# A change to a kernel

A Trainium2 kernel in raw Bass. Each change is traced through the code before it is run; then its result is given, and at the end why.

## The inputs

From the reference program:

~~~python
D_MODEL = 1024
BATCH = 1
SEQ = 512
DEPTH = 1
DEC_BATCH = 1
DEC_SEQ = 64
PAST_LEN = 512
CHUNK = 64
Q_BLOCK = 128
EPS = 1e-6
R_HEADS = 4
R_DK = 128
R_DV = 2 * R_DK
ROPE_BASE = 10000.0
D_HEADS = 4
D_DH = 128
D_DV = 2 * D_DH
R_QK_W = R_HEADS * R_DK
R_V_W = R_HEADS * R_DV
D_QK_W = D_HEADS * 2 * D_DH
D_V_W = D_HEADS * D_DV
SPLITS = (R_QK_W, R_QK_W, R_V_W, R_V_W, D_QK_W, D_QK_W, D_V_W, D_MODEL, D_MODEL)
SPLIT_POINTS = tuple(int(s) for s in np.cumsum(SPLITS)[:-1])
IN_W = int(sum(SPLITS))
N_GROUPS = 4
EXP_PER_GROUP = 4
N_EXPERTS = N_GROUPS * EXP_PER_GROUP
TOP_K = 2
D_FF = 512
kernel_name = "hybrid_retention_diffattn_hmoe_stream_step"
F32 = jnp.float32
_drawn_inputs = setup_inputs
def setup_inputs(seed: int = 0) -> dict:
    key = jax.random.key(seed)
    ks = jax.random.split(key, 32)
    nrm = lambda k, shape, scale: jax.random.normal(k, shape, F32) * scale
    gain = lambda k, shape: 1.0 + 0.02 * jax.random.normal(k, shape, F32)
    L = DEPTH
    return {
        "x_prompt": nrm(ks[0], (BATCH, SEQ, D_MODEL), 1.0),
        "x_sample": nrm(ks[1], (DEC_BATCH, DEC_SEQ, D_MODEL), 1.0),
        "cache_k": nrm(ks[2], (L, DEC_BATCH, PAST_LEN, D_HEADS, 2 * D_DH), 1.0),
        "cache_v": nrm(ks[3], (L, DEC_BATCH, PAST_LEN, D_HEADS, D_DV), 1.0),
        "state_ret": nrm(ks[4], (L, DEC_BATCH, R_HEADS, R_DK, R_DV), 1.0),
        "g_mix": gain(ks[5], (L, D_MODEL)),
        "w_in": nrm(ks[6], (L, D_MODEL, IN_W), D_MODEL ** -0.5),
        "g_q": gain(ks[7], (L, D_DH)),
        "g_k": gain(ks[8], (L, D_DH)),
        "lambda_q1": nrm(ks[9], (L, D_DH), 0.1),
        "lambda_k1": nrm(ks[10], (L, D_DH), 0.1),
        "lambda_q2": nrm(ks[11], (L, D_DH), 0.1),
        "lambda_k2": nrm(ks[12], (L, D_DH), 0.1),
        "g_ret": gain(ks[13], (L, R_DV)),
        "w_ret_o": nrm(ks[14], (L, R_V_W, D_MODEL), R_V_W ** -0.5),
        "g_sub": gain(ks[15], (L, D_DV)),
        "w_diff_o": nrm(ks[16], (L, D_V_W, D_MODEL), D_V_W ** -0.5),
        "w_out": nrm(ks[17], (L, D_MODEL, D_MODEL), D_MODEL ** -0.5),
        "g_ffn": gain(ks[18], (L, D_MODEL)),
        "w_group": nrm(ks[19], (L, D_MODEL, N_GROUPS), D_MODEL ** -0.5),
        "b_group": nrm(ks[20], (L, N_GROUPS), 0.01),
        "w_expert": nrm(ks[21], (L, D_MODEL, N_EXPERTS), D_MODEL ** -0.5),
        "b_expert": nrm(ks[22], (L, N_EXPERTS), 0.01),
        "w_gate": nrm(ks[23], (L, N_EXPERTS, D_MODEL, D_FF), D_MODEL ** -0.5),
        "w_up": nrm(ks[24], (L, N_EXPERTS, D_MODEL, D_FF), D_MODEL ** -0.5),
        "w_down": nrm(ks[25], (L, N_EXPERTS, D_FF, D_MODEL), D_FF ** -0.5),
    }
def setup_inputs(seed=0):
    import zlib
    import numpy as np
    out = dict(_drawn_inputs(seed))
    spreads = {}
    factors = {'g_k': 2.703,
     'g_ret': 2.899,
     'g_sub': 7.526,
     'b_group': 18.273,
     'b_expert': 16.227,
     'g_ffn': 3.097}
    for name, (base, spread) in spreads.items():
        noise = np.random.default_rng([zlib.crc32(name.encode()), seed]).standard_normal(out[name].shape)
        drawn = base * np.exp(spread * noise) if base else spread * noise
        out[name] = __import__('jax').numpy.asarray(drawn.astype(out[name].dtype))
    for name, factor in factors.items():
        out[name] = (out[name] * factor).astype(out[name].dtype)
    return out
~~~

## The kernel

This version passes the check below. Parts that the changes do not touch are left out, as marked.

~~~python
import math
import numpy as np
import concourse.bass as bass
from concourse import mybir
P = 128
D_MODEL = 1024
PROMPT = 512
SAMPLE = 64
PAST = 512
CHUNK = 64
TT = 5
PT = PROMPT // P
ROWS = TT * P
REAL = PROMPT + SAMPLE
EPS = 1e-6
H = 4
DK = 128
DV = 256
# ... lines 19 to 23 left out
CAP = TT * P
XW = D_MODEL + 32
# ... lines 26 to 41 left out
UNITS = H * TT
KEYS = PROMPT + PAST + SAMPLE
SC = DK ** -0.5
NEG = -1e30
HEAD_USES = 7
LAM_INIT = 0.8 - 0.6 * math.exp(0.0)
SINK = ROWS
SECTION = [("k", 4096, 0), ("k", 4608, 512), ("q", 3072, 0), ("q", 3584, 512), ("rq", 0, 0), ("rk", 512, 0),
# ... lines 50 to 53 left out
def shape_constants():
# ... lines 55 to 58 left out
    gen = np.concatenate([np.eye(P), (p[:, None] < p[None, :]), np.ones((P, P)), tok,
                          np.tile(CAP * e, (P, 1)), np.tile(NE - e, (P, 1)),
                          PAD + P * (e // EPG % 2) + p[:, None]], axis=1).astype(f)
    empty = np.zeros((2, P, XW), f)
    empty[:, :, D_MODEL] = SINK + np.arange(2 * P).reshape(2, P)
    inv = (f(1.0) / (f(10000.0) ** np.linspace(0.0, 1.0, DK // 2, dtype=f))).astype(f)
    ang = (tok.astype(f)[:, :, None] * inv[None, None, :]).astype(f).astype(np.float64)
    rot = np.stack([np.cos(ang), np.sin(ang), np.cos(ang) * SC, np.sin(ang) * SC], axis=1).astype(f)
    dec = np.zeros((P, H, P))
    inter = np.zeros((P, H, P))
    wk = np.zeros((P, TT, H))
    m, n = p[:, None], p[None, :]
    seen = (m // CHUNK) <= (n // CHUNK)
    for h, g in enumerate(GAMMA):
        apart = np.where((m // CHUNK) == (n // CHUNK), np.abs(n - m), n - m)
        dec[:, h] = np.where(seen, g ** np.where(seen, apart, 0).astype(np.float64), 0.0)
        inter[:, h] = g ** (p[None, :] + 1.0)
        for t in range(PT):
# ... lines 77 to 84 stand in the diff
    def __call__(self, ins):
        self.n += 1
        ins.then_inc(self.sem, 1)
        self.eng.wait_ge(self.sem, self.base + self.n)
def build(nc, a, o):
# ... lines 90 to 92 left out
    end = [0]
    def at(name, shape, dt, offset):
        size = (2 if dt == mybir.dt.bfloat16 else 4) * int(np.prod(shape[1:]))
        end[0] = offset + (size + 31) // 32 * 32
        assert end[0] <= nc.sbuf_top, (name, end[0])
        return nc.alloc_sbuf_tensor_at(name, shape, dt, offset=offset)
    def after(name, shape, dt):
        return at(name, shape, dt, end[0])
# ... lines 101 to 108 left out
    gen = after("gen", [P, 3 * P + TT + 3 * NE], f32)
# ... lines 110 to 118 left out
    end[0] = GSUB + 4 * (DV + 2 * DK)
# ... lines 120 to 130 left out
    X = end[0]
    stage_at = [X + 10240, X + 20480, X]
    stage = [at(f"stage{i}", [P, TT, COLS], f32, stage_at[i]) for i in range(3)]
    ring = stage[2]
    x_tok = at("x_tok", [P, TT, D_MODEL], f32, X + 30720)
    h_tok = after("h_tok", [P, 2, D_MODEL], f32)
    gmix = after("gmix", [P, D_MODEL], f32)
    sq_x = at("sq_x", [P, D_MODEL], f32, X + 98304)
    rot = at("rot", [P, 4, TT, DK // 2], f32, X + 77312)
    rot_tmp = after("rot_tmp", [P, 4, H, DK // 2], f32)
    sq_tmp = after("sq_tmp", [P, COLS], f32)
    od = at("od", [P, TT, D_MODEL], f32, X + 10240)
    k_tok = at("k_tok", [P, TT, DV], f32, X + 30720)
    kc_tok = after("kc_tok", [P, PT, DV], f32)
    q_tok = after("q_tok", [P, TT, DV], f32)
# ... lines 146 to 166 stand in the diff
    rqT = after("rqT", [P, ROWS], f32)
# ... lines 168 to 178 stand in the diff
    md, x2 = od, ro
    rows_out = at("rows_out", [P, TT, XW], f32, X + 9600)
    assert end[0] <= X + 30720
    lt = at("lt", [P, NR], f32, X + 38912)
# ... lines 183 to 226 left out
    ps = nc.alloc_psum_tensor("ps", [P, 8, COLS], f32)
    psf = ps[:, :, :].rearrange("p b c -> p (b c)")
    def scratch(name, rows, cols):
        return nc.dram_tensor(name, (rows, cols), f32, kind="Internal").ap()
# ... lines 231 to 238 left out
    def sem(name):
        return nc.alloc_semaphore(name)
# ... lines 241 to 247 left out
    act_step, dve_step, pool_step = sem("act_step"), sem("dve_step"), sem("pool_step")
    fold_ready, folded = sem("fold_ready"), sem("folded")
    z_ready, z_evacuated, z_staged = sem("z_ready"), sem("z_evacuated"), sem("z_staged")
# ... lines 251 to 259 stand in the diff
    rqk_in = [sem("rqk_in0"), sem("rqk_in1")]
    rv_in = [sem("rv_in0"), sem("rv_in1")]
    st_loaded = sem("st_loaded")
    s_ready, s_decayed, kw_ready, qint_ready = sem("s_ready"), sem("s_decayed"), sem("kw_ready"), sem("qint_ready")
# ... lines 264 to 313 left out
    def dense_hi(act, n):
# ... lines 315 to 319 left out
        nc.scalar.copy(hi_slots[dense_hi_at(n)], raw_slots[dense_raw(n)]).then_inc(hi_ready, 1)
    def dense_lo(dve, n):
        dve.wait_ge(hi_ready, n + 1)
        nc.vector.tensor_tensor(lo_slots[dense_raw(n)], raw_slots[dense_raw(n)], hi_slots[dense_hi_at(n)].bitcast(f32),
                                ALU.subtract).then_inc(lo_ready, 1)
    def split_hi(act, j, i, q):
# ... lines 326 to 333 left out
        nc.scalar.copy(hi_of(i, q), raw_of(i, q)).then_inc(hi_ready, 1)
# ... lines 335 to 338 left out
    def split_lo(dve, j, i, q):
        dve.wait_ge(hi_ready, number(j, i, q) + 1)
        nc.vector.tensor_tensor(lo_of(i, q), raw_of(i, q), hi_of(i, q).bitcast(f32),
                                ALU.subtract).then_inc(lo_ready, 1)
# ... lines 343 to 349 left out
    def wait_out(eng, x, t):
        if x < 4:
            wait_product(eng, p_ready, IN_CHUNKS, IN_CHUNKS + x, t)
        elif t != ORDER[-1]:
            eng.wait_ge(p_ready, 4 * (TT - 1) + 2 * ORDER.index(t) + x - 3)
# ... lines 355 to 358 left out
    def product(out, s_h, s_l, w_h, w_l, first, last):
        nc.tensor.matmul(out, s_h, w_h, start=first, stop=False)
        nc.tensor.matmul(out, s_l, w_h, start=False, stop=False)
        return nc.tensor.matmul(out, s_h, w_l, start=False, stop=last)
    HEAD_AT = {1: (0, 1), 2: (2, 3), 3: (4, 5), 4: (6,)}
    small = [("head", 0, k) for k in range(HEAD_USES)]
    for g_ in range(UNITS + TT * (H - 1)):
        if 1 <= g_ <= UNITS:
            small += [("mix", g_ - 1, k) for k in range(2 if (g_ - 1) % TT == PT else 1)]
        if g_ < UNITS - TT:
            small += [("head", g_ // TT + 1, k) for k in HEAD_AT.get(g_ % TT, ())]
        if g_ >= UNITS - 1 and g_ % TT == PT:
            small += [("ret", (g_ - UNITS + 1) // TT, k) for k in range(3)]
# ... lines 372 to 377 stand in the diff
        return (t + 1) * P if t < PT else PAST + SAMPLE
    def scores_view(g):
        t = g % TT
        if t < PT:
            return ps[:, 2:4, 0:unit_width(t)]
        return psf[:, 2 * COLS:2 * COLS + 2 * (PAST + SAMPLE)].rearrange("p (m c) -> p m c", m=2)
    def source_unit(s, t):
        return 2 * TT * s + 2 * (ORDER.index(t) if s == 4 else t)
# ... lines 386 to 390 left out
    def _(sp):
        def dense_load(n):
            if n == LAST:
                sp.wait_ge(state_stored, 32 * H)
# ... lines 395 to 405 left out
        sp.dma_start(gen[:, :], a["c_gen"]).then_inc(gen_in, 16)
# ... lines 407 to 411 left out
        for n in range(2, N0):
            dense_load(n)
            g = n - BPC * IN_CHUNKS
            if 0 <= g < NG:
                e = EPG * g
                sp.dma_start(x_slots[e * CAP:(e + EPG) * CAP, :].rearrange("(e c) x -> c e x", e=EPG)[0:P, :, :],
                             a["c_empty"][g % 2].unsqueeze(1).to_broadcast([P, EPG, XW])).then_inc(slots_empty, 16)
# ... lines 419 to 422 left out
        def expert_load(j, i, q, e, kind, part):
# ... lines 424 to 440 left out
            if kind == "w_down":
                src = w[e, part * 256:(part + 1) * 256, :].rearrange("(p k) c -> p k c", p=P)
                dst = raw_of(i, q).rearrange("p (k c) -> p k c", k=2)
            else:
                src = w[e, part * 512:(part + 1) * 512, :].rearrange("(p k) c -> p k c", p=P)
                dst = raw_of(i, q).rearrange("p (k c) -> p k c", k=4)
            sp.dma_start(dst, src).then_inc(full_of(i, q), 16)
# ... lines 448 to 470 left out
    def _(pool):
        own = Steps(pool, pool_step)
        dma = pool.dma_start
        pool.wait_ge(x_in[PT], 16)
        dma(rot[:, :, :, :], a["c_rot"].rearrange("p (a t c) -> p a t c", a=4, t=TT)).then_inc(rot_in, 16)
        dma(gq[:, :], a["g_q"][0].partition_broadcast(P)).then_inc(rot_in, 16)
        dma(gk[:, :], a["g_k"][0].partition_broadcast(P)).then_inc(rot_in, 16)
        dma(gret[:, :], a["g_ret"][0].partition_broadcast(P)).then_inc(rot_in, 16)
        dma(gsub[:, :], a["g_sub"][0].partition_broadcast(P)).then_inc(rot_in, 16)
        dma(r_bias[:, 0:NG], a["b_group"][0].partition_broadcast(P)).then_inc(rot_in, 16)
        dma(r_bias[:, NG:NG + NE], a["b_expert"][0].partition_broadcast(P)).then_inc(rot_in, 16)
        def load_keys(h):
            lo, up = h * DV, (h + 1) * DV
            dma(k_tok[:, 0:PT, :], tiles(z["k"], lo, up, 0, PT)).then_inc(kq_in, 16)
            dma(k_tok[0:SAMPLE, PT, :], z["k"][PROMPT:REAL, lo:up]).then_inc(kq_in, 16)
            dma(kc_tok[:, :, :], a["cache_k"][0, 0, :, h, :].rearrange("(t p) c -> p t c", p=P)).then_inc(kq_in, 16)
            dma(q_tok[:, :, :], tiles(z["q"], lo, up)).then_inc(kq_in, 16)
        def load_values(h):
# ... lines 489 to 496 stand in the diff
        def load_ret_values(h):
            dma(rv_tok[:, h % 2, :, :], tiles(z["rv"], h * DV, (h + 1) * DV)).then_inc(rv_in[h % 2], 16)
        def load_state(h):
            dma(st_in[:, :], a["state_ret"][0, 0, h]).then_inc(st_loaded, 16)
        def store_states(h):
            pool.wait_ge(state_evacuated, TT * (h + 1))
            dma(o["s_prompt"][h], st_out[:, 0, :]).then_inc(state_stored, 16)
            dma(o["s_sample"][h], st_out[:, 1, :]).then_inc(state_stored, 16)
        def load_gate(kind, half, i):
            c0 = half * COLS
            if kind == "x":
                dma(gate[i][:, 0:PT, :], tiles(a["x_prompt"][0], c0, c0 + COLS, 0, PT)).then_inc(gate_in[i], 16)
                dma(gate[i][0:SAMPLE, PT, :], a["x_sample"][0][:, c0:c0 + COLS]).then_inc(gate_in[i], 16)
            else:
                dma(gate[i][:, :, :], tiles(z[kind], c0, c0 + COLS)).then_inc(gate_in[i], 16)
        for c, (kind, _, c0) in enumerate(SECTION[0:PURE]):
            if c == PURE - 1:
                pool.wait_ge(tr_evacuated, small_n["head", 0, HEAD_USES - 1] + 1)
# ... lines 515 to 520 stand in the diff
                pool.wait_ge(z_evacuated, TT * (c + 1))
            if kind in "kv":
                dma(tiles(z[kind], c0, c0 + COLS, 0, PT), stage[c % 3][:, 0:PT, :]).then_inc(stage_stored[c % 3], 16)
                dma(z[kind][PROMPT:REAL, c0:c0 + COLS], stage[c % 3][0:SAMPLE, PT, :])\
                    .then_inc(stage_stored[c % 3], 16)
            else:
                dma(tiles(z[kind], c0, c0 + COLS), stage[c % 3][:, :, :]).then_inc(stage_stored[c % 3], 16)
            if c == 4:
                for s in range(3):
                    pool.wait_ge(stage_stored[s], stored(3, s))
# ... lines 531 to 537 stand in the diff
            h = g // TT
            if g < UNITS:
# ... lines 540 to 551 stand in the diff
                    c_ret = a["c_ret"]
                    load_ret_keys(0)
                    load_ret_keys(1)
                    dma(decay[:, :, :], c_ret[:, 0:H * P].rearrange("p (h c) -> p h c", h=H)).then_inc(ret_in, 16)
                    dma(inter[:, :, :], c_ret[:, H * P:2 * H * P].rearrange("p (h c) -> p h c", h=H))\
                        .then_inc(ret_in, 16)
                    dma(wk[:, :, :], c_ret[:, 2 * H * P:].rearrange("p (t h) -> p t h", h=H))\
                        .then_inc(ret_in, 16)
                if g == 16:
                    pool.wait_ge(av_ready, 15)
# ... lines 562 to 573 stand in the diff
                    pool.wait_ge(tr_evacuated, small_n["ret", h, 2] + 1)
                    load_ret_keys(h + 2)
                if t == 0 and h >= 1:
                    pool.wait_ge(state_evacuated, TT * h)
                    load_state(h)
                    if h + 1 < H:
                        load_ret_values(h + 1)
                    store_states(h - 1)
                if r == 17:
                    pool.wait_ge(kw_ready, H)
                    pool.wait_ge(tr_evacuated, small_n["ret", H - 1, 2] + 1)
# ... lines 585 to 587 left out
            kind, _, c0 = SECTION[c]
            pool.wait_ge(z_evacuated, u + 1)
            dma(z[kind][t * P:(t + 1) * P, c0:c0 + COLS], ring[:, t, :]).then_inc(ring_stored[t], 16)
        pool.wait_ge(state_evacuated, UNITS)
# ... lines 592 to 596 left out
        pool.wait_ge(ro_squared, UNITS)
        load_gate("gr", 0, 4)
        store_states(H - 1)
        dma(gffn[:, :], a["g_ffn"][0].partition_broadcast(P)).then_inc(router_in, 16)
        pool.wait_ge(src_ready, 2 * TT)
        dma(w_r[:, :, 0:NG], a["w_group"][0].rearrange("(k p) c -> p k c", p=P)).then_inc(router_in, 16)
        dma(gffn_col[:, :], a["g_ffn_col"]).then_inc(router_in, 16)
        dma(w_r[:, :, NG:NG + NE], a["w_expert"][0].rearrange("(k p) c -> p k c", p=P)).then_inc(router_in, 16)
# ... lines 605 to 619 left out
        def load_rows(j, i):
            if j == 0:
                dma(x_exp[i % 2][:, :], x_slots[CAP * EXPERT[i]:CAP * EXPERT[i] + P, :]).then_inc(x_loaded[i % 2], 16)
# ... lines 623 to 672 left out
    def _(act):
        own = Steps(act, act_step)
# ... lines 675 to 679 left out
        def lower_half(bank):
            nc.scalar.copy(fold[:, :], ps[SAMPLE:P, bank, :]).then_inc(fold_ready, 1)
# ... lines 682 to 736 left out
        def evacuate(key, pairs):
            act.wait_ge(tr_ready, small_n[key] + 1)
            for n, (dst, src) in enumerate(pairs):
                ins = nc.scalar.copy(dst, src)
                if n == len(pairs) - 1:
                    ins.then_inc(tr_evacuated, 1)
                else:
                    ins.then_inc(act_step, 1)
                    own.n += 1
        def head_part(h, k):
            hb, key = h % 2, ("head", h, k)
            bank = small_bank(key)
            if k < 6:
                m, part = divmod(k, 3)
                evacuate(key, [((kT[hb][:, m, 0:PROMPT], kT[hb][:, m, PROMPT:PROMPT + PAST],
                                 qT[hb][:, m, 0:PROMPT])[part], bank)])
            else:
                evacuate(key, [(kT[hb][:, :, PROMPT + PAST:KEYS],
                                bank[:, 0:2 * SAMPLE].rearrange("p (m c) -> p m c", m=2)),
                               (qT[hb][:, :, PROMPT:ROWS], bank[:, P:3 * P].rearrange("p (m c) -> p m c", m=2))])
# ... lines 757 to 766 stand in the diff
            evacuate(("ret", h, 0), [(rqT[:, 0:PROMPT], small_bank(("ret", h, 0)))])
            evacuate(("ret", h, 1), [(rkT[:, 0:PROMPT], small_bank(("ret", h, 1)))])
            bank = small_bank(("ret", h, 2))
            evacuate(("ret", h, 2), [(rqT[:, PROMPT:ROWS], bank[:, 0:P]), (rkT[:, PROMPT:ROWS], bank[:, P:2 * P])])
        def square_o(u):
# ... lines 772 to 775 left out
            nc.scalar.activation(sq_att[:, :], od[:, t, h * DV:(h + 1) * DV], ACT.Square,
# ... lines 777 to 791 left out
        def exps(t):
            rows = slice(0, P if t < PT else SAMPLE)
            act.wait_ge(top_ready, ORDER.index(t) + 1)
# ... lines 795 to 801 left out
        for c in range(PURE):
            kind = SECTION[c][0]
            for t in range(TT):
                if c == PURE - 1 and t == 1:
                    act.wait_ge(lam_dots, 1)
                    nc.scalar.activation(lam[:, 2:4], lam[:, 0:2], ACT.Exp).then_inc(lam_exps, 1)
# ... lines 808 to 811 left out
                        head_part(0, k)
                evacuate_z(c, t)
                if t in (1, 2):
# ... lines 815 to 820 stand in the diff
            if g >= 1:
                mixed_part(g - 1)
            act.wait_ge(max_ready, g + 1)
            width = unit_width(t)
            for m in range(2):
# ... lines 826 to 831 stand in the diff
                        act.wait_ge(z_staged, len(DVE_CHUNKS))
                    head_part(h + 1, k)
            if g == UNITS - 1:
# ... lines 835 to 840 left out
        for r in range(UNITS):
            h, t = divmod(r, TT)
            c = PURE + H + h
            if r == 0:
                mixed_part(UNITS - 1)
            if t == PT and h + 1 < H:
# ... lines 847 to 909 left out
        def act_hi(i, e):
            act.wait_ge(a_tr, e + 1)
            nc.scalar.copy(a_parts(i)[0], ps[:, 4, :].rearrange("p (k c) -> p k c", k=FK)).then_inc(ahi_ready, 1)
# ... lines 913 to 926 left out
        def step(j, i, last=False):
# ... lines 928 to 959 left out
    def _(dve):
        own = Steps(dve, dve_step)
        v = nc.vector
        roots = [0]
        def ask_root(src, count):
            roots[0] += 1
            v.tensor_scalar(stat[:, 1, :, :], src, 1.0 / count, EPS, ALU.mult, ALU.add).then_inc(ms_ready, 1)
# ... lines 967 to 969 left out
        def source_lo(s, t):
            for half in range(2):
# ... lines 972 to 974 left out
                hi = s_hi[:, ks, t * P:t * P + rows]
                lo = s_lo[:, ks, t * P:t * P + rows] if t < PT else s_hi[:, ks, t * P + rows:t * P + 2 * rows]
                v.tensor_tensor(lo, ps[:, source_bank(u), :].rearrange("p (k c) -> p k c", k=4)[:, :, 0:rows],
                                hi.bitcast(f32), ALU.subtract).then_inc(slo_ready, 1)
# ... lines 979 to 1016 left out
        def normed_heads(c):
# ... lines 1018 to 1020 left out
            rstd = stat[:, 3, :, :].rearrange("p t (h o) -> p (t h) o", o=1).to_broadcast([P, TT * H, DK])
            own(v.tensor_tensor(heads, heads, rstd, ALU.mult))
# ... lines 1023 to 1035 stand in the diff
                dve.wait_ge(z_staged, DVE_CHUNKS.index(c))
            if c == PURE - 1:
                lambdas()
            for t in range(TT):
# ... lines 1040 to 1046 left out
                if kind in ("rq", "rk"):
# ... lines 1048 to 1057 left out
                    v.tensor_tensor(x_a, rot_tmp[:, 0], rot_tmp[:, 1], ALU.subtract).then_inc(dve_step, 1)
                    own.n += 1
                    last = v.tensor_tensor(x_b, rot_tmp[:, 2], rot_tmp[:, 3], ALU.add)
# ... lines 1061 to 1069 left out
        def mixed(u):
            width = unit_width(u % TT)
            dve.wait_ge(exp_ready, 2 * (u + 1))
            p1, p2 = prob[:, 0, 0:width], prob[:, 1, 0:width]
            own(v.reciprocal(coef[:, u, :], sums[:, u, :]))
# ... lines 1075 to 1080 stand in the diff
                dve.wait_ge(stage_stored[s], stored(PURE - 1, s))
            dve.wait_ge(av_ready, u + 1)
            v.tensor_copy(od[:, t, h * DV:(h + 1) * DV], ps[:, 7, 0:DV]).then_inc(o_copied, 1)
# ... lines 1084 to 1093 stand in the diff
                sum_dense(c)
            if g >= 1:
                keep_o(g - 1)
        def head_norm(dst, t, gain):
            for h in range(H):
                part = dst[:, t, h * DV:(h + 1) * DV]
                ins = v.scalar_tensor_tensor(part, part, stat[:, 3, t, h:h + 1], gain[:, :], ALU.mult, ALU.mult)
                yield ins
        def norm_attention(t):
            for h, ins in enumerate(head_norm(od, t, gsub)):
                if h < H - 1:
# ... lines 1105 to 1108 left out
        def keep_state(r):
            h, t = divmod(r, TT)
            dve.wait_ge(state_ready, r + 1)
            if t == 0:
                ins = v.tensor_copy(state[:, :], ps[:, 4, 0:DV])
            elif t < PT:
# ... lines 1115 to 1118 left out
                ins = v.scalar_tensor_tensor(out, state[:, :], GAMMA[h] ** P, ps[:, 4, 0:DV], ALU.mult, ALU.add)
            else:
                dve.wait_ge(st_loaded, 16 * (h + 1))
# ... lines 1122 to 1127 stand in the diff
            c = PURE + H + h
            if t == 0:
                dve.wait_ge(tr_evacuated, small_n["ret", h, 2] + 1)
                v.tensor_tensor(q_int[:, 1:TT, :], rqT[:, P:ROWS].rearrange("p (t c) -> p t c", c=P),
# ... lines 1132 to 1134 left out
            v.tensor_tensor(sT[0:rows, r % 2, :], ps[0:rows, 2 + r % 2, 0:P], decay[0:rows, h, :], ALU.mult)\
# ... lines 1136 to 1144 left out
            if r == 2:
                dve.wait_ge(o_squared, UNITS)
                ask_root(stat[:, 0, :, :], DV)
            if r == 3:
                take_root()
                own(v.tensor_scalar(stat[:, 3, :, :], stat[:, 3, :, :], 1.0 - LAM_INIT, None, ALU.mult))
                dve.wait_ge(o_copied, UNITS)
# ... lines 1152 to 1158 left out
            v.tensor_copy(ro[:, t, h * DV:(h + 1) * DV], ps[:, 7, 0:DV]).then_inc(ro_copied, 1)
# ... lines 1160 to 1163 left out
        dve.wait_ge(ro_squared, UNITS)
        dve.wait_ge(ro_copied, UNITS)
# ... lines 1166 to 1232 left out
        def root_of_tile(t):
            rows = slice(0, P if t < PT else SAMPLE)
            dve.wait_ge(x2_rooted, ORDER.index(t) + 1)
            own(v.reciprocal(x2_rms[rows, 1, t:t + 1], x2_rms[rows, 0, t:t + 1]))
        def choose(t):
            rows = slice(0, P if t < PT else SAMPLE)
            rstd, got = x2_rms[rows, 1, t:t + 1], ps[:, 2, t * 2 * NR:(t + 1) * 2 * NR]
            dve.wait_ge(logits_ready, ORDER.index(t) + 1)
# ... lines 1241 to 1266 left out
        def place_rows(t):
            rows = slice(0, P if t < PT else SAMPLE)
            w_out = rows_out[rows, t, D_MODEL + 1:D_MODEL + 1 + NE]
            dve.wait_ge(exps_ready, ORDER.index(t) + 1)
# ... lines 1271 to 1275 left out
            dve.wait_ge(pos_ready, ORDER.index(t) + 1)
# ... lines 1277 to 1331 left out
        def x_parts(i, e):
            for half in range(2):
# ... lines 1334 to 1337 left out
                v.tensor_tensor(x_lo[:, part, :], ps[:, 5 + half, :].rearrange("p (k c) -> p k c", k=4),
                                x_hi[:, part, :].bitcast(f32), ALU.subtract).then_inc(xlo_ready, 1)
# ... lines 1340 to 1342 left out
        def act_lo(i, e):
            dve.wait_ge(ahi_ready, e + 1)
            v.tensor_tensor(a_parts(i)[1], ps[:, 4, :].rearrange("p (k c) -> p k c", k=FK),
                            a_parts(i)[0].bitcast(f32), ALU.subtract).then_inc(alo_ready, 1)
        def step(j, i, last=False):
# ... lines 1348 to 1357 left out
        before = own.n
# ... lines 1359 to 1379 left out
    def _(pe):
        mm, transpose = nc.tensor.matmul, nc.tensor.transpose
        def source(s, t, src):
            for half in range(2):
                u = source_unit(s, t) + half
                if u == 2 * TT:
                    pe.wait_ge(tr_evacuated, len(small))
# ... lines 1387 to 1393 left out
        def dense(s, c, t, ready, within=None):
# ... lines 1395 to 1403 left out
            bank, rows = ps[:, u % 2, :], slice(t * P, (t + 1) * P)
            for k in range(KC):
                half, kk = divmod(k, 4)
                n, cols = BPC * c + half, slice(kk * COLS, (kk + 1) * COLS)
# ... lines 1408 to 1410 left out
                if t < PT:
                    last = product(bank, s_hi[:, k, rows], s_lo[:, k, rows], w_h, w_l, k == 0, k == KC - 1)
                else:
                    mm(bank, s_hi[:, k, rows], w_h, start=k == 0, stop=False)
                    last = mm(bank, s_hi[:, k, rows], w_l, start=False, stop=k == KC - 1)
# ... lines 1416 to 1418 left out
                    route(within)
            if not ends:
                last.then_inc(ready, 1)
# ... lines 1422 to 1427 stand in the diff
                last = transpose(out(bank), src, ident[0:rows, 0:rows])
            last.then_inc(tr_ready, 1)
        def four(tile_of):
            return [(lambda bank, t=t: bank[:, t * P:(t + 1) * P], tile_of(t)) for t in range(PT)]
        def head_part(h, k):
            if k == 0:
                pe.wait_ge(kq_in, 64 * (h + 1))
            if k < 6:
                m, part = divmod(k, 3)
                cols = slice(m * DK, (m + 1) * DK)
# ... lines 1438 to 1443 left out
        def ret_part(h):
            pe.wait_ge(rqk_in[h % 2], 32 * (h // 2 + 1))
            for k, parts in enumerate(([(rq_tok, t) for t in range(PT)], [(rk_tok, t) for t in range(PT)],
                                       [(rq_tok, PT), (rk_tok, PT)])):
                transposes(("ret", h, k), [(lambda b, n=n: b[:, n * P:(n + 1) * P], src[:, h % 2, t, :])
                                           for n, (src, t) in enumerate(parts)])
        def scores(g):
            h, t = divmod(g, TT)
            hb, width = h % 2, unit_width(t)
            pe.wait_ge(tr_evacuated, small_n["head", h, HEAD_USES - 1] + 1)
            if g:
                pe.wait_ge(exp_ready, 2 * g)
            base = 2 * COLS
            for m in range(2):
# ... lines 1458 to 1466 stand in the diff
                    mm(psf[:, first:first + cut], q, kT[hb][:, m, PROMPT:PROMPT + cut], start=True, stop=True)
                    last = mm(psf[:, first + cut:first + width], q, kT[hb][:, m, PROMPT + cut:KEYS],
                              start=True, stop=True)
            last.then_inc(scores_ready, 1)
        def transposed_mix(u):
            mixed = prob[:, 0, :]
            pe.wait_ge(mix_ready, u + 1)
            n = min(u % TT + 1, PT)
            transposes(("mix", u, 0), four(lambda k: mixed[:, k * P:(k + 1) * P])[0:n])
            if u % TT == PT:
# ... lines 1477 to 1495 stand in the diff
            pe.wait_ge(src_ready, t + 1)
            source(0, t, h_tok[:, t % 2, :])
        first_source(0)
        first_source(1)
        for c in range(PURE):
            for t in range(TT):
                if c == PURE - 2 and t >= 2:
                    for k in ((0, 1, 2), (3, 4), (5, 6))[t - 2]:
                        head_part(0, k)
                dense(0, c, t, z_ready)
# ... lines 1506 to 1512 stand in the diff
                transposed_mix(g - 1)
            scores(g)
            if h + 1 < H:
                for k in HEAD_AT.get(t, ()):
                    head_part(h + 1, k)
            if g == UNITS - 1:
# ... lines 1519 to 1522 left out
        def ret_scores(r):
            h, t = divmod(r, TT)
            pe.wait_ge(tr_evacuated, small_n["ret", h, 2] + 1)
            if r < 2:
                pe.wait_ge(exp_ready, 2 * UNITS)
# ... lines 1528 to 1532 left out
        def ret_out(r):
            h, t = divmod(r, TT)
            hb = h % 2
            if t == 0:
                pe.wait_ge(rv_in[hb], 16 * (h // 2 + 1))
            pe.wait_ge(s_decayed, r + 1)
            if r == 0:
                pe.wait_ge(o_copied, UNITS)
# ... lines 1541 to 1713 left out
    return sum(32 if SECTION[k][0] in ("k", "v") else 16 for k in range(min(c + 1, PURE)) if k % 3 == s)
# ... lines 1715 to 1736 left out
~~~

## The check

Each version is built for the chip and then run in the instruction-level simulator with its race detector on. The run must end, and the outputs must be finite and agree with the reference within bounds. A version can fail by a data race, a semaphore race, a deadlock, NaN or inf, wrong values, a read of memory that it has not written, or a refusal by the build. The simulator fills memory that was never written with NaN and refuses most reads of bytes that still belong to an earlier tile. The race detector takes semaphore waits and drains, with what follows from them, as order. Queue order serves between TensorE's matmuls and transposes, except in the row-tile case below; on another engine it does not order a compute instruction's write after an earlier compute instruction's read, whatever the distance. It also counts as data races, when nothing orders them, two engines on one PSUM bank and 32-partition quadrant, reads included; two matmuls from different row tiles of one tiling mode into one bank and quadrant; and two Pool instructions in which different Q7 cores both read or both write the same 16 partitions, the cores being counted from each operand's start partition. A wait on an engine's compute instruction covers its earlier compute instructions. Most reads of SBUF or PSUM bytes last written under another tensor's name are refused, padding included.

## Change 1, to the kernel above

~~~diff
--- before.py
+++ after.py
@@ -77,8 +77,7 @@
             wk[:, t, h] = g ** (P - 1.0 - p)
         wk[:SAMPLE, PT, h] = g ** (SAMPLE - 1.0 - p[:SAMPLE])
     ret = np.concatenate([dec.reshape(P, -1), inter.reshape(P, -1), wk.reshape(P, -1)], axis=1).astype(f)
-    hide = np.concatenate([np.where(p < CHUNK, NEG, 0.0), np.where(p >= CHUNK, 1.0, 0.0)])[None, :].astype(f)
-    return {"c_gen": gen, "c_rot": rot.reshape(P, -1), "c_ret": ret, "c_hide": hide, "c_empty": empty}
+    return {"c_gen": gen, "c_rot": rot.reshape(P, -1), "c_ret": ret, "c_empty": empty}
 class Steps:
     def __init__(self, eng, sem):
         self.eng, self.sem, self.n, self.base = eng, sem, 0, 0
@@ -146,21 +145,24 @@
     kT0, qT0 = after("kT0", [P, 2, KEYS], f32), after("qT0", [P, 2, ROWS], f32)
     assert end[0] == X + 58880
     v_tok = after("v_tok", [P, 2, TT, DV], f32)
-    vc_tok = after("vc_tok", [P, 2, PT, DV], f32)
+    v_lo = at("v_lo", [P, 2, TT, DV], f32r, X + 58880)
+    vc_tok, vc_hi = after("vc_tok", [P, PT, DV], f32), after("vc_hi", [P, PT, DV], f32r)
+    vc_lo = at("vc_lo", [P, PT, DV], f32r, X + 69120)
+    end[0] = X + 77312
     kT1, qT1 = after("kT1", [P, 2, KEYS], f32), after("qT1", [P, 2, ROWS], f32)
     kT, qT = (kT0, kT1), (qT0, qT1)
     prob = after("prob", [P, 2, PAST + SAMPLE], f32)
     lam_in = at("lam_in", [P, 4, DK], f32, X + 91136)
-    aT = at("aT", [P, TT, P], f32, X + 95744)
+    aT_hi, aT_lo = at("aT_hi", [P, TT, P], f32r, X + 95744), after("aT_lo", [P, TT, P], f32r)
     sq_att = after("sq_att", [P, DV], f32)
-    hide_in = after("hide_in", [1, 2 * P], f32)
-    hide = after("hide", [1, 2 * P], bf16)
+    v_hi = after("v_hi", [P, TT, DV], f32r)
     decay = at("decay", [P, H, P], f32, X + 30720)
     inter = after("inter", [P, H, P], f32)
     wk = after("wk", [P, TT, H], f32)
     kw = after("kw", [P, TT, DK], f32)
     q_int = after("q_int", [P, TT, P], f32)
     state = after("state", [P, DV], f32)
+    sT = after("sT", [P, 2, P], f32)
     assert end[0] <= X + 45056
     rq_tok = at("rq_tok", [P, 2, TT, DK], f32, X + 45056)
     rk_tok = after("rk_tok", [P, 2, TT, DK], f32)
@@ -168,11 +170,10 @@
     sq_ret = after("sq_ret", [P, DV], f32)
     assert end[0] <= X + 58880
     rv_tok = v_tok
-    rkT = at("rkT", [P, ROWS], f32, X + 69120)
-    st_in = after("st_in", [P, DV], f32)
+    rkT = at("rkT", [P, ROWS], f32, X + 107008)
+    st_in = at("st_in", [P, DV], f32, X + 71680)
     st_out = at("st_out", [P, 2, DV], f32, X + 73216)
     ro = at("ro", [P, TT, D_MODEL], f32, X + 77312)
-    sT = at("sT", [P, 2, P], f32, X + 100352)
     gate_at = [X + 45056, X + 58880, X, X + 30720, X + 98304]
     gate = [at(f"gate{i}", [P, TT, COLS], f32, gate_at[i]) for i in range(5)]
     gffn = at("gffn", [P, D_MODEL], f32, X + 40960)
@@ -251,9 +252,10 @@
     stage_stored = [sem(f"stage_stored{i}") for i in range(3)]
     ring_stored = [sem(f"ring_stored{t}") for t in range(TT)]
     kq_in, lam_loaded = sem("kq_in"), sem("lam_loaded")
-    v_in = [sem("v_in0"), sem("v_in1")]
+    v_in, vc_in = [sem("v_in0"), sem("v_in1")], sem("vc_in")
+    vhi_ready, vlo_ready, mix_low = sem("vhi_ready"), sem("vlo_ready"), sem("mix_low")
     tr_ready, tr_evacuated = sem("tr_ready"), sem("tr_evacuated")
-    lam_dots, lam_exps, mask_ready = sem("lam_dots"), sem("lam_exps"), sem("mask_ready")
+    lam_dots, lam_exps = sem("lam_dots"), sem("lam_exps")
     scores_ready, max_ready, exp_ready = sem("scores_ready"), sem("max_ready"), sem("exp_ready")
     mix_ready = sem("mix_ready")
     av_ready, o_squared, o_copied = sem("av_ready"), sem("o_squared"), sem("o_copied")
@@ -372,6 +374,15 @@
     small_n = {key: n for n, key in enumerate(small)}
     def small_bank(key):
         return ps[:, 5 + small_n[key] % 2, :]
+    V_TILES = (((0, 0),), ((1, 0),), ((2, 0), (0, 1)), ((3, 0), (1, 1)), ((4, 0), (2, 1), (3, 1)))
+    def values_split(h, t):
+        return (TT + PT) * h + sum(len(V_TILES[k]) for k in range(t + 1))
+    def value_parts(h, t, cached):
+        if cached:
+            return vc_tok[:, t, :], vc_hi[:, t, :], vc_lo[:, t, :]
+        rows = slice(0, P if t < PT else SAMPLE)
+        return v_tok[rows, h % 2, t, :], v_hi[rows, t, :], v_lo[rows, h % 2, t, :]
+    mixes = [key for key in small if key[0] == "mix"]
     def mix_uses(u):
         return 2 if u % TT == PT else 1
     def unit_width(t):
@@ -489,8 +500,8 @@
             lo, up = h * DV, (h + 1) * DV
             dma(v_tok[:, h % 2, 0:PT, :], tiles(z["v"], lo, up, 0, PT)).then_inc(v_in[h % 2], 16)
             dma(v_tok[0:SAMPLE, h % 2, PT, :], z["v"][PROMPT:REAL, lo:up]).then_inc(v_in[h % 2], 16)
-            dma(vc_tok[:, h % 2, :, :], a["cache_v"][0, 0, :, h, :].rearrange("(t p) c -> p t c", p=P))\
-                .then_inc(v_in[h % 2], 16)
+        def load_cached_values(h):
+            dma(vc_tok[:, :, :], a["cache_v"][0, 0, :, h, :].rearrange("(t p) c -> p t c", p=P)).then_inc(vc_in, 16)
         def load_ret_keys(h):
             dma(rq_tok[:, h % 2, :, :], tiles(z["rq"], h * DK, (h + 1) * DK)).then_inc(rqk_in[h % 2], 16)
             dma(rk_tok[:, h % 2, :, :], tiles(z["rk"], h * DK, (h + 1) * DK)).then_inc(rqk_in[h % 2], 16)
@@ -515,6 +526,7 @@
                 load_keys(1)
                 pool.wait_ge(stage_stored[0], stored(PURE - 2, 0))
                 load_values(0)
+                load_cached_values(0)
             if c in DVE_CHUNKS:
                 pool.wait_ge(z_staged, DVE_CHUNKS.index(c) + 1)
             else:
@@ -531,7 +543,6 @@
                 load_keys(0)
                 for n, name in enumerate(("lambda_q1", "lambda_k1", "lambda_q2", "lambda_k2")):
                     dma(lam_in[:, n, :], a[name][0].partition_broadcast(P)).then_inc(lam_loaded, 16)
-                dma(hide_in[:, :], a["c_hide"]).then_inc(lam_loaded, 16)
         for u in range(TT * PURE, TT * IN_CHUNKS):
             c, t = divmod(u, TT)
             g = u - TT * PURE
@@ -540,12 +551,15 @@
                 if t == 0 and 1 <= h and h + 1 < H:
                     pool.wait_ge(tr_evacuated, small_n["head", h, HEAD_USES - 1] + 1)
                     load_keys(h + 1)
-                if t == 1 and h + 1 < H:
+                if t == 1:
                     if h == 0:
                         for s in range(3):
                             pool.wait_ge(stage_stored[s], stored(PURE - 1, s))
-                    pool.wait_ge(av_ready, TT * h)
-                    load_values(h + 1)
+                    else:
+                        pool.wait_ge(av_ready, TT * h)
+                        load_cached_values(h)
+                    if h + 1 < H:
+                        load_values(h + 1)
                 if g == 15:
                     pool.wait_ge(tr_evacuated, small_n["head", H - 1, HEAD_USES - 1] + 1)
                     pool.wait_ge(scores_ready, 15)
@@ -562,12 +576,12 @@
                     for k in range(TT):
                         pool.wait_ge(ring_stored[k], 32)
                     load_ret_values(0)
-                    load_state(0)
             else:
                 r = g - UNITS
                 h = r // TT
                 if r == 1:
                     pool.wait_ge(av_ready, UNITS)
+                    load_state(0)
                     load_ret_values(1)
                 if r in (2, 7):
                     pool.wait_ge(kw_ready, h + 1)
@@ -757,10 +771,10 @@
         def mixed_part(u):
             n = min(u % TT + 1, PT)
             key = ("mix", u, 0)
-            evacuate(key, [(aT[:, 0:n, :], small_bank(key)[:, 0:n * P].rearrange("p (k c) -> p k c", k=n))])
+            evacuate(key, [(aT_hi[:, 0:n, :], small_bank(key)[:, 0:n * P].rearrange("p (k c) -> p k c", k=n))])
             if u % TT == PT:
                 key = ("mix", u, 1)
-                evacuate(key, [(aT[0:SAMPLE, PT, :], small_bank(key)[0:SAMPLE, 0:P])])
+                evacuate(key, [(aT_hi[0:SAMPLE, PT, :], small_bank(key)[0:SAMPLE, 0:P])])
         def ret_part(h):
             if h:
                 act.wait_ge(qint_ready, h)
@@ -815,6 +829,17 @@
                     dense_hi(act, 2 * c + 1 + t)
             if kind in ("k", "q"):
                 root()
+        def values_hi(h, t):
+            act.wait_ge(v_in[h % 2], 32 * (h // 2 + 1))
+            if h and t == 0:
+                act.wait_ge(av_ready, TT * h - 1)
+            for k, cached in V_TILES[t]:
+                if k == PT and h:
+                    act.wait_ge(av_ready, TT * h)
+                if cached:
+                    act.wait_ge(vc_in, 16 * (h + 1))
+                src, hi, _ = value_parts(h, k, cached)
+                nc.scalar.copy(hi, src).then_inc(vhi_ready, 1)
         for g in range(UNITS):
             h, t = divmod(g, TT)
             c = PURE + h
@@ -826,6 +851,7 @@
                 nc.scalar.activation(prob[:, m, 0:width], scores_view(g)[:, m, :], ACT.Exp,
                                      bias=neg_max[:, g, m:m + 1], scale=SC,
                                      accum_out=sums[:, g, m:m + 1]).then_inc(exp_ready, 1)
+            values_hi(h, t)
             if h + 1 < H:
                 for k in HEAD_AT.get(t, ()):
                     if h == 0 and k == 0:
@@ -1023,13 +1049,12 @@
             v.tensor_tensor(heads, heads, gain[:, :].unsqueeze(1).to_broadcast([P, TT * H, DK]),
                             ALU.mult).then_inc(z_staged, 1)
         def lambdas():
-            dve.wait_ge(lam_loaded, 80)
+            dve.wait_ge(lam_loaded, 64)
             own(v.tensor_tensor(lam_in[:, 0::2, :], lam_in[:, 0::2, :], lam_in[:, 1::2, :], ALU.mult))
             v.tensor_reduce(lam[:, 0:2], lam_in[:, 0::2, :], AX.X, ALU.add).then_inc(lam_dots, 1)
             dve.wait_ge(lam_exps, 1)
             own(v.tensor_tensor(lam[:, 0:1], lam[:, 2:3], lam[:, 3:4], ALU.subtract))
             own(v.tensor_scalar(lam[:, 1:2], lam[:, 0:1], LAM_INIT, None, ALU.add))
-            v.tensor_copy(hide[:, :], hide_in[:, :]).then_inc(mask_ready, 1)
         for c, (kind, _, _) in enumerate(SECTION[0:PURE]):
             zc = stage[c % 3][:, :, :]
             if c in DVE_CHUNKS[1:]:
@@ -1075,6 +1100,22 @@
             own(v.tensor_tensor(coef[:, u, 1:2], coef[:, u, 1:2], lam[:, 1:2], ALU.mult))
             own(v.tensor_scalar(p2, p2, coef[:, u, 1:2], None, ALU.mult))
             v.scalar_tensor_tensor(p1, p1, coef[:, u, 0:1], p2, ALU.mult, ALU.subtract).then_inc(mix_ready, 1)
+        def mixed_low(u):
+            for k in range(mix_uses(u)):
+                key = ("mix", u, k)
+                dve.wait_ge(tr_evacuated, small_n[key] + 1)
+                n, bank = min(u % TT + 1, PT), small_bank(key)
+                if k == 0:
+                    v.tensor_tensor(aT_lo[:, 0:n, :], bank[:, 0:n * P].rearrange("p (k c) -> p k c", k=n),
+                                    aT_hi[:, 0:n, :].bitcast(f32), ALU.subtract).then_inc(mix_low, 1)
+                else:
+                    v.tensor_tensor(aT_lo[0:SAMPLE, PT, :], bank[0:SAMPLE, 0:P],
+                                    aT_hi[0:SAMPLE, PT, :].bitcast(f32), ALU.subtract).then_inc(mix_low, 1)
+        def values_lo(h, t):
+            for n, (k, cached) in enumerate(V_TILES[t]):
+                dve.wait_ge(vhi_ready, values_split(h, t) - len(V_TILES[t]) + n + 1)
+                src, hi, lo = value_parts(h, k, cached)
+                v.tensor_tensor(lo, src, hi.bitcast(f32), ALU.subtract).then_inc(vlo_ready, 1)
         def keep_o(u):
             h, t = divmod(u, TT)
             for s in range(2 if u == 0 else 0):
@@ -1084,10 +1125,15 @@
         for g in range(UNITS):
             h, t = divmod(g, TT)
             c = PURE + h
+            if g >= 1:
+                mixed_low(g - 1)
             dve.wait_ge(scores_ready, g + 1)
+            if t < PT:
+                own(v.memset(ps[0:CHUNK, 2:4, unit_width(t) - CHUNK:unit_width(t)], NEG))
             own(v.tensor_reduce(neg_max[:, g, :], scores_view(g), AX.X, ALU.max))
             v.tensor_scalar(neg_max[:, g, :], neg_max[:, g, :], -SC, None, ALU.mult).then_inc(max_ready, 1)
             mixed(g)
+            values_lo(h, t)
             if t in (1, 2):
                 dense_lo(dve, 2 * c + 1 + t)
             if t == PT:
@@ -1122,6 +1168,7 @@
                 ins = v.scalar_tensor_tensor(st_out[:, 1, :], st_in[:, :], GAMMA[h] ** SAMPLE, ps[:, 4, DV:2 * DV],
                                              ALU.mult, ALU.add)
             ins.then_inc(state_evacuated, 1)
+        mixed_low(UNITS - 1)
         dve.wait_ge(ret_in, 48)
         for r in range(UNITS):
             h, t = divmod(r, TT)
@@ -1422,6 +1469,9 @@
         def transposes(key, parts):
             if small_n[key] >= 2:
                 pe.wait_ge(tr_evacuated, small_n[key] - 1)
+                ahead = small[small_n[key] - 2]
+                if ahead in mixes:
+                    pe.wait_ge(mix_low, mixes.index(ahead) + 1)
             bank = small_bank(key)
             for out, src in parts:
                 rows = src.shape[0]
@@ -1458,9 +1508,7 @@
                 q = qT[hb][:, m, t * P:(t + 1) * P]
                 if t < PT:
                     out = ps[:, 2 + m, 0:width]
-                    mm(out, q, kT[hb][:, m, 0:width], start=True, stop=False)
-                    last = mm(out[:, width - P:width], hide[0:1, 0:P], hide[0:1, P:2 * P],
-                              start=False, stop=True)
+                    last = mm(out, q, kT[hb][:, m, 0:width], start=True, stop=True)
                 else:
                     first, width = base + m * (PAST + SAMPLE), PAST + SAMPLE
                     cut = COLS - first % COLS
@@ -1477,19 +1525,21 @@
                 transposes(("mix", u, 1), [(lambda b: b[0:SAMPLE, 0:P], mixed[:, PAST:PAST + SAMPLE])])
         def weighted_values(u):
             uh, ut = divmod(u, TT)
-            if ut == 0:
-                pe.wait_ge(v_in[uh % 2], 48 * (uh // 2 + 1))
             if u >= 1:
                 pe.wait_ge(o_copied, u)
-            pe.wait_ge(tr_evacuated, small_n["mix", u, mix_uses(u) - 1] + 1)
+            pe.wait_ge(vlo_ready, values_split(uh, ut))
+            pe.wait_ge(mix_low, mixes.index(("mix", u, mix_uses(u) - 1)) + 1)
             out = ps[:, 7, 0:DV]
             if ut < PT:
                 for k in range(ut + 1):
-                    last = mm(out, aT[:, k, :], v_tok[:, uh % 2, k, :], start=k == 0, stop=k == ut)
+                    _, v_h, v_l = value_parts(uh, k, 0)
+                    last = product(out, aT_hi[:, k, :], aT_lo[:, k, :], v_h, v_l, k == 0, k == ut)
             else:
                 for k in range(PT):
-                    mm(out, aT[:, k, :], vc_tok[:, uh % 2, k, :], start=k == 0, stop=False)
-                last = mm(out, aT[0:SAMPLE, PT, :], v_tok[0:SAMPLE, uh % 2, PT, :], start=False, stop=True)
+                    _, v_h, v_l = value_parts(uh, k, 1)
+                    product(out, aT_hi[:, k, :], aT_lo[:, k, :], v_h, v_l, k == 0, False)
+                _, v_h, v_l = value_parts(uh, PT, 0)
+                last = product(out, aT_hi[0:SAMPLE, PT, :], aT_lo[0:SAMPLE, PT, :], v_h, v_l, False, True)
             last.then_inc(av_ready, 1)
         pe.wait_ge(gen_in, 16)
         def first_source(t):
@@ -1506,7 +1556,6 @@
                 if c == 0:
                     for k in ((2, 3), (4,), (), (), ())[t]:
                         first_source(k)
-        pe.wait_ge(mask_ready, 1)
         for g in range(UNITS):
             h, t = divmod(g, TT)
             if g >= 1:
~~~

### Trace

**1. The diff, hunk by hunk.**
- `shape_constants`: `c_hide` goes.
- SBUF:
  - `v_lo` (f32r) is laid over `v_tok`.
  - `vc_tok` becomes single, with `vc_hi`, and with `vc_lo` laid over `vc_tok`.
  - `aT` becomes `aT_hi` and `aT_lo`.
  - `v_hi` is new, and `hide` and `hide_in` go.
  - `sT` and `rkT` move.
- Semaphores: `vc_in`, `vhi_ready`, `vlo_ready` and `mix_low` are new; `mask_ready` goes.
- Helpers: `V_TILES`, `values_split`, `value_parts`, `mixes`.
- Pool: cached values load on their own; `load_state(0)` moves to r = 1.
- ACT: `aT_hi` evacuation and `values_hi`.
- DVE: `lam_loaded` 64, `mixed_low`, `values_lo`, and a memset on banks 2 and 3.
- PE: `transposes` also waits on `mix_low`; the mask matmul goes; `weighted_values` uses `product`.

**2. Byte map (offsets from X).**
- `v_tok`/`v_lo` 58880..69120, `vc_tok`/`vc_lo` 69120..73216, `vc_hi` 73216..77312.
- `kT1` ..86016, `qT1` ..91136, `prob` ..95744.
- `aT_hi` ..98304, `aT_lo` ..100864, `sq_att` ..101888, `v_hi` ..107008, `rkT` ..109568.
- `decay` 30720, `inter` 32768, `wk` 34816, `kw` 34912, `q_int` 37472, `state` 40032, `sT` 41056..42080, which satisfies `assert end[0] <= X + 45056`.

The old top here was `gate[4]` at 98304 + 10240 = 108544, so growth is 1024 bytes. X and lines 183 to 226 are left out, so neither the total nor an overlap with tensors declared there can be formed.

**3. Do the moved tensors meet live neighbours?**
- `sT` lies on `q_tok` (39936..45056). The last `q_tok` reads are head 3's transposes. They precede scores(15), and the DVE has waited on `scores_ready` 20 before r = 0.
- `gffn` (40960..45056) lies over `sT`. Its DMA follows `pool.wait_ge(ro_squared, UNITS)`, which follows the PE's last read of `sT`.
- `gate[4]` covers `aT_lo`, `sq_att`, `v_hi` and part of `rkT`, and loads after the same wait.
- `ro` (77312..97792) meets `aT_hi` only in tile 4 for heads 2 and 3. By then the DVE has waited on PE products that follow unit 19, and that unit waited on `mix_low`.
- `st_in` (71680..72704) lies in `vc_lo`; `load_state(0)` now follows `pool.wait_ge(av_ready, UNITS)`. The DVE needs `st_loaded` 16 only at r = 4, and the next load is at r = 5.
- `st_out` lies in `vc_hi` and is written from r = 3, after `state_ready`. The PE's wait on `o_copied` UNITS in `ret_out(0)` shows unit 19 finished first.

**4. Counts of the value splits.** `V_TILES` has 1 + 1 + 2 + 2 + 3 = 9 entries, equal to `TT + PT`. Head 0 gives `values_split` 1, 2, 4, 6, 9; head 1 at t = 0 gives 10. `values_lo(1, 0)` waits for 10 - 1 + 0 + 1 = 10, the tenth ACT copy. Unit (h, 3) needs v tiles 0..3, which are in the first 6. Unit (h, 4) needs `v` tile 4 and four cached tiles, all within 9. Counts agree.

**5. Is `v_tok` read after `v_lo` has replaced it?** For each tile ACT reads `v_tok`, increments `vhi_ready`, and only then does the DVE read it and write `v_lo` at the same addresses. The PE reads `v_lo` after `vlo_ready`. The slot is refilled for head h+1 after `pool.wait_ge(av_ready, TT * h)`, when head h-1 is done. The DMA writes under `v_tok`, and ACT waits for 32 on that slot's semaphore (64 for h = 2 and 3), which is two DMAs per load. Sample rows 64..127 are neither loaded nor read, as `rows` is 0:64. `load_ret_values(0)` fills slot 0 after `av_ready` 15, while head 3 uses slot 1.

**6. The single `v_hi` and `vc_hi`.** At h = 1, t = 0, ACT overwrites `v_hi` tile 0. The old readers of tiles 0..3 are units up to 3, and `act.wait_ge(av_ready, TT * h - 1)` waits for 4, which covers unit 3. Tile 4 is read by unit 4, and its overwrite waits for 5. `vc_hi` tile 0 is overwritten at t = 2 after `vc_in` 32, whose DMA was issued after `av_ready` 5. The same Pool wait protects `vc_lo` from the new `vc_tok` load. All are ordered by semaphores, not by distance.

**7. Can these waits form a cycle?** At g = 5, ACT waits on `av_ready` 4, unit 3. Its inputs are `mix_low` through unit 3 (DVE start of g = 4), `vlo_ready` 6 (DVE g = 3) and `o_copied` 3. None needs ACT at g = 5. At g = 7, ACT needs `vc_in` 32, issued in Pool iteration 6 after `z_evacuated` for g = 5 and `av_ready` 5. Unit 4 needs nothing from ACT at g = 7. Head 3's cached load is reached because the guard is now `if t == 1:`. The call site of `weighted_values` is left out; `keep_o(g - 1)` at the end of DVE iteration g fits it in PE iteration g.

**8. Correction to step 7.** With `keep_o(g - 1)`, unit g-1 finishes in iteration g, so `av_ready` 4 (unit 3) comes in iteration 4. The conclusion for ACT at g = 5 stands. `mixed_low(g - 1)` opens DVE iteration g, before `keep_o(g - 1)`, so unit g-1's `mix_low` is available.

**9. Banks 5 and 6 now have a second reader.** ACT evacuates key n, then the DVE waits on `tr_evacuated` n+1 and reads the same bank. The next writer of that bank is key n+2. `ahead = small[small_n[key] - 2]` finds the mix key, and the PE waits on `mixes.index(ahead) + 1`. For g = 1 the keys are mix(0), head 0, head 1; head 1 waits on `mix_low` 1, given by the DVE at the start of g = 1. Unit 4's two keys fall in opposite banks, and the DVE takes them in `mixes` order. The last keys, mix(19, 0) and (19, 1), are awaited by ret(1, 0) and ret(1, 1). ACT's next read of the bank follows that PE write, so ACT and DVE do not meet there.

**10. `aT_hi` and `aT_lo` are single.** ACT writes `aT_hi` for u after `tr_ready` of mix u. That PE instruction follows unit u-1's product, and a wait covers earlier PE instructions. Unit u-1 also waited on `mix_low`, so the DVE's read is covered. The DVE's `aT_lo` write inherits the same chain through `tr_evacuated`.

**11. The DVE before the retention loop.** `mixed_low(UNITS - 1)` waits for ACT's `mixed_part(UNITS - 1)` at r = 0. Could the PE need a DVE result of r = 0 before transposing mix 19? Printed `ret_scores(0)` waits on `tr_evacuated` and `exp_ready` only, and `ret_out(0)` waits on `o_copied` UNITS, so it must come after unit 19 anyway. The PE loop is left out; the printed lines show no cycle.

**12. The mask.** The old matmul added NEG for query rows below 64 in columns 64.. of the last 128. The memset covers partitions 0:64, banks 2 and 3, the last 64 of `unit_width(t)`: 64..128 at t = 0, 448..512 at t = 3. It follows `scores_ready`, and `own` orders it before the reduce. ACT reads after `max_ready`, and the next PE write waits on `exp_ready`. The Trainium skill's PSUM page allows 4-byte VectorE writes and says they do not change written bits; the next scores use `start=True`. Masked entries exponentiate to 0.

**13. Removed waits.** `lam_loaded` now totals 4 x 16 = 64, matching the wait. `mask_ready` guarded `hide`, which is gone. `lam_in` under `prob` is read by the DVE before `max_ready` 1, and ACT's exps wait on that.

**14. Product legality and numbers.** Both operands are f32r, written as f32r by ACT and the DVE, and the output is 256 fp32 columns of bank 7. The three terms hi·hi, lo·hi, hi·lo match `product`'s arguments. For unit 4, `start` is true only for cached tile 0, and `stop` only on the last sample product. `mixed_low` has one PSUM input, legal on VectorE. All new inputs start at partition 0.

**15. Weighing.** No fault was found. The riskiest new access is the DVE's second read of banks 5 and 6 against the next transpose, closed by `pe.wait_ge(mix_low, mixes.index(ahead) + 1)`. What remains is unseen: 1 KiB of growth at the top, buffers in lines 183 to 226, and the PE's order after g = 19. The forecast is a pass.

Verdict before the run: it passes the check (chance of passing: 80 in 100).

### Result

The version passed the check. It also gave the right result on a Trainium2 chip.

## Why change 1 passed

A near version failed with a data race:

~~~text
RaceCondition: Single-core race (core 0)
WRITE(sT_117) without proper synchronization with prior op WRITE(aT_lo_100) which is DVE instruction #398, but this WRITE is only synchronized with DVE instructions through #395.
Prior Instruction I-5177 : DVE TensorTensor wait:S[tr_evacuated]>=55 out=[dt.float32r@aT_lo_100_set+512:[[640, 64], [1, 128]]] in=[dt.float32@ps_set+2560:[[4096, 64], [1, 128]], dt.float32@aT_hi_99_set+512:[[640, 64], [1, 128]]] op=AluOpType.subtract  update:S[mix_low]++1
[cut]
~~~

From that version to this one:

~~~diff
--- before.py
+++ after.py
@@ -163,4 +163,5 @@
     q_int = after("q_int", [P, TT, P], f32)
     state = after("state", [P, DV], f32)
+    sT = after("sT", [P, 2, P], f32)
     assert end[0] <= X + 45056
     rq_tok = at("rq_tok", [P, 2, TT, DK], f32, X + 45056)
@@ -174,5 +175,4 @@
     st_out = at("st_out", [P, 2, DV], f32, X + 73216)
     ro = at("ro", [P, TT, D_MODEL], f32, X + 77312)
-    sT = at("sT", [P, 2, P], f32, X + 100352)
     gate_at = [X + 45056, X + 58880, X, X + 30720, X + 98304]
     gate = [at(f"gate{i}", [P, TT, COLS], f32, gate_at[i]) for i in range(5)]
~~~

The easiest place to break was `sT`. `aT_lo` is 2560 bytes at X + 98304, ending at X + 100864. The near version kept `sT` at X + 100352, so its slot 0 (512 bytes) covered exactly `aT_lo[:, PT, :]`.

The message shows this. The earlier write has offset 512 elements (2048 bytes, hence X + 100352), 64 partitions, and a wait of 55. Recounted, 55 is `small_n` of `("mix", 19, 1)` plus 1, so this is `mixed_low(UNITS - 1)`. The later write is to `sT`, likely the r = 0 `v.tensor_tensor(sT[0:rows, r % 2, :]`. It is ordered only after DVE #395, while the `aT_lo` write is #398 and signals `mix_low`, on which no printed DVE line waits. Unit 19's PE read of the same bytes was likely exposed too (not run).

In this version `sT = after("sT", [P, 2, P], f32)` follows `state`, giving 41056..42080. Those bytes belonged to `q_tok`, whose last PE reads precede `scores_ready` 20, on which the DVE has waited.

The rule comes from the message: DVE queue order does not by itself order two writes of the same bytes under different names.

The trace in hindsight. The forecast was right. Step 3 decided it, with step 2's addresses: `sT` at 41056..42080 lies on `q_tok` (39936..45056), of the printed tensors the last one used there before it (`x_tok` is earlier, `gffn` later), and the PE's last reads there precede the DVE's `scores_ready` 20. The trace never noted that the old place, 100352, lay inside `aT_lo`. It ranked the banks 5 and 6 reader as riskiest, where the near run broke on `sT`.

Recounted: the map, 9 splits per head, `mix_low` 1 for head 1's second key, and 64 for `lam_loaded` all agree. 

Steps 7, 8, 10 and 11 rested on left-out call sites and the PE order after unit 19. The result settles those doubts and the 1 KiB growth at the top.

To carry over. When a change enlarges or splits a buffer, recompute the byte range of every tensor placed at a fixed offset beside it. For each overlap, unless one instruction makes both accesses, find the wait or explicit drain that separates the last access under the old name from the first write under the new one, even when both writes are on VectorE.
